# A change to a kernel

A Trainium2 kernel in raw Bass. Each change is traced through the code before it is run; then its result is given, and at the end why.

## The inputs

From the reference program:

~~~python
D_MODEL = 1024
BATCH = 1
SEQ = 512
DEPTH = 1
DEC_BATCH = 8
DEC_SEQ = 16
PAST_LEN = 1024
CHUNK = 64
GM_CHUNK = 128
GM_HEADS = 8
GM_HEAD_DIM = 128
GM_WIDTH = GM_HEADS * GM_HEAD_DIM
SSD_HEADS = 16
SSD_HEAD_DIM = 64
SSD_WIDTH = SSD_HEADS * SSD_HEAD_DIM
SSD_GROUPS = 2
SSD_STATE = 128
CONV_W = 4
CONV_DIM = SSD_WIDTH + 2 * SSD_GROUPS * SSD_STATE
D_MIX = GM_WIDTH + SSD_WIDTH
D_IN_PROJ = 2 * GM_WIDTH + SSD_WIDTH + CONV_DIM + SSD_HEADS
D_FF = 2816
N_MOD = 9
EPS = 1e-6
kernel_name = "hymba_gmlp_ssd_macaron_adaln_stream"
_drawn_inputs = setup_inputs
def setup_inputs(seed: int = 0) -> dict:
    key = jax.random.key(seed)
    ks = jax.random.split(key, 25)
    f32 = jnp.float32
    def nrm(k, shape, s):
        return jax.random.normal(k, shape, f32) * s
    dt0 = jnp.exp(jax.random.uniform(ks[17], (DEPTH, SSD_HEADS), f32, math.log(1e-3), math.log(1e-1)))
    return {
        "x_prompt": nrm(ks[0], (BATCH, SEQ, D_MODEL), 1.0),
        "x_sample": nrm(ks[1], (DEC_BATCH, DEC_SEQ, D_MODEL), 1.0),
        "state_ssm": nrm(ks[2], (DEPTH, DEC_BATCH, SSD_HEADS, SSD_HEAD_DIM, SSD_STATE), 0.1),
        "state_conv": nrm(ks[3], (DEPTH, DEC_BATCH, CONV_W - 1, CONV_DIM), 0.5),
        "c_prompt": nrm(ks[4], (BATCH, D_MODEL), 1.0),
        "c_sample": nrm(ks[5], (DEC_BATCH, D_MODEL), 1.0),
        "w_ada": nrm(ks[6], (DEPTH, D_MODEL, N_MOD * D_MODEL), 0.5 * D_MODEL ** -0.5),
        "b_ada": nrm(ks[7], (DEPTH, N_MOD * D_MODEL), 0.02),
        "norm_g": 1.0 + nrm(ks[8], (DEPTH, 3, D_MODEL), 0.02),
        "ffn_w1": nrm(ks[9], (DEPTH, 2, D_MODEL, 2 * D_FF), D_MODEL ** -0.5),
        "ffn_w2": nrm(ks[10], (DEPTH, 2, D_FF, D_MODEL), D_FF ** -0.5),
        "w_in": nrm(ks[11], (DEPTH, D_MODEL, D_IN_PROJ), D_MODEL ** -0.5),
        "gm_norm_g": 1.0 + nrm(ks[12], (DEPTH, GM_WIDTH), 0.02),
        "gm_ws": nrm(ks[13], (DEPTH, GM_HEADS, GM_CHUNK, GM_CHUNK), GM_CHUNK ** -0.5),
        "gm_b": 1.0 + nrm(ks[14], (DEPTH, GM_HEADS, GM_CHUNK), 0.02),
        "conv_w": nrm(ks[15], (DEPTH, CONV_W, CONV_DIM), CONV_W ** -0.5),
        "conv_b": nrm(ks[16], (DEPTH, CONV_DIM), 0.02),
        "dt_bias": dt0 + jnp.log(-jnp.expm1(-dt0)),
        "a_log": jnp.log(jax.random.uniform(ks[18], (DEPTH, SSD_HEADS), f32, 1.0, 16.0)),
        "d_skip": 1.0 + nrm(ks[19], (DEPTH, SSD_HEADS), 0.1),
        "ssd_norm_g": 1.0 + nrm(ks[20], (DEPTH, SSD_WIDTH), 0.02),
        "w_out": nrm(ks[21], (DEPTH, D_MIX, D_MODEL), D_MIX ** -0.5),
        "final_norm_g": 1.0 + nrm(ks[22], (D_MODEL,), 0.02),
        "w_ada_final": nrm(ks[23], (D_MODEL, 2 * D_MODEL), 0.5 * D_MODEL ** -0.5),
        "b_ada_final": nrm(ks[24], (2 * D_MODEL,), 0.02),
    }
def setup_inputs(seed=0):
    import zlib
    import numpy as np
    out = dict(_drawn_inputs(seed))
    spreads = {}
    factors = {'gm_norm_g': 8.398,
     'gm_b': 46.035,
     'd_skip': 5.295,
     'ssd_norm_g': 32.939,
     'final_norm_g': 2.875,
     'b_ada_final': 2.833}
    for name, (base, spread) in spreads.items():
        noise = np.random.default_rng([zlib.crc32(name.encode()), seed]).standard_normal(out[name].shape)
        drawn = base * np.exp(spread * noise) if base else spread * noise
        out[name] = __import__('jax').numpy.asarray(drawn.astype(out[name].dtype))
    for name, factor in factors.items():
        out[name] = (out[name] * factor).astype(out[name].dtype)
    return out
~~~

## The kernel

This version passes the check below. Parts that the changes do not touch are left out, as marked.

~~~python
from contextlib import ExitStack
import concourse.bass as bass
from concourse import mybir
F32 = mybir.dt.float32
F32R = mybir.dt.float32r
ACT = mybir.ActivationFunctionType
ALU = mybir.AluOpType
AX = mybir.AxisListType
P = 128
D_MODEL = 1024
SEQ = 512
DEC_BATCH = 8
DEC_SEQ = 16
TOK = SEQ + DEC_BATCH * DEC_SEQ
HALF = TOK // 2
BANK = 512
TT = TOK // P
ST = TT - 1
KD = D_MODEL // P
NSTR = 1 + DEC_BATCH
GRP = TOK // DEC_SEQ
D_FF = 2816
FF_TILES = D_FF // P
# ... lines 24 to 29 left out
HG = HEADS // SSD_G
# ... lines 31 to 39 left out
MODT = (N_MOD + 2) * KD
# ... lines 41 to 45 left out
CONV_N = PAD - (CONV_W - 1)
# ... lines 47 to 60 left out
def trunk_program(nc, x_prompt, x_sample, state_ssm, state_conv, c_prompt, c_sample, w_ada, b_ada, norm_g,
# ... lines 62 to 65 left out
    def sb(name, shape, dt=F32, stack=None):
        return (stack or top).enter_context(nc.sbuf_tensor(name, shape, dt))
    def ps(name, cols):
        return top.enter_context(nc.psum_tensor(name, [P, cols], F32))
    def sem(name):
        return top.enter_context(nc.semaphore(name))
    xT = sb("xT", [P, KD * TOK])
# ... lines 73 to 77 left out
    modc = sb("modc", [P, MODT, NSTR])
    gate = sb("gate", [P, 3, KD * GRP])
    par = sb("par", [P, N_PAR])
    ident = sb("ident", [P, P])
    ones_mean = sb("ones_mean", [P, P])
    ones = sb("ones", [P, P])
    upto = sb("upto", [P, 2, P])
    after = sb("after", [P, 2, P])
    stream_of = sb("stream_of", [P, DEC_BATCH])
    rT = sb("rT", [P, TOK])
    ssum = sb("ssum", [P, TOK])
    sq = sb("sq", [P, TOK])
    tmp = [sb(f"tmp{i}", [P, TOK]) for i in range(2)]
# ... lines 91 to 96 stand in the diff
    quadsum = sb("quadsum", [P, NSTR])
    vecs = sb("vecs", [P, 3, HEADS])
    reg = ExitStack()
    ada_raw = [sb(f"ada_raw{i}", [P, KD * ADA_COLS], stack=reg) for i in range(ADA_RING)]
    ada_row = [sb(f"ada_row{i}", [P, ADA_COLS], stack=reg) for i in range(2)]
    c_row = sb("c_row", [NSTR, D_MODEL], stack=reg)
    c_sil = sb("c_sil", [NSTR, D_MODEL], stack=reg)
# ... lines 104 to 152 left out
    gm_hi = sb("gm_hi", [P, KD * TOK], F32R, sub)
    gm_lo = sb("gm_lo", [P, KD * TOK], F32R, sub)
# ... lines 155 to 160 left out
    acc = [ps("acc0", 2 * BANK), ps("acc1", 2 * BANK)]
    pB = ps("pB", 2 * BANK)
    pC = ps("pC", 2 * BANK)
# ... lines 164 to 178 left out
    whi_done, wlo_done = sem("whi_done"), sem("wlo_done")
    unit_done = sem("unit_done")
    acc_free = [sem(f"acc_free{i}") for i in range(2)]
# ... lines 182 to 188 stand in the diff
    st_in, st_tr, st_done = sem("st_in"), sem("st_tr"), sem("st_done")
    dt_tr, dt_z_ready, dt_e_ready = sem("dt_tr"), sem("dt_z_ready"), sem("dt_e_ready")
    pad0_ready = sem("pad0_ready")
# ... lines 192 to 228 left out
    def half(t, h):
        return t[:, h * BANK:h * BANK + HALF]
    def half_of(ap, h):
        return ap[:, h * HALF:(h + 1) * HALF]
    def by_group(ap3):
        return ap3.rearrange("p h (g t) -> p h g t", t=DEC_SEQ)
    def by_stream(ap, n=DEC_SEQ):
        return ap.rearrange("p (b t) -> p b t", t=n)
# ... lines 237 to 256 left out
    U_DT = ffn_units
    U_X = U_DT + 1
    U_Z = U_X + CT
    U_V = U_Z + KD
    U_OG = U_V + 2 * KD
    U_OY = U_OG + KD
    U_F1 = U_OY + KD
# ... lines 264 to 280 left out
    class Steps:
        def __init__(self, eng, s):
            self.eng, self.s, self.n, self.i, self.start, self.per = eng, s, 0, None, 0, 0
        def done(self, ins):
            ins.then_inc(self.s, 1)
            self.n += 1
            v = self.n if self.i is None else self.i * self.per + (self.n - self.start * self.per)
            self.eng.wait_ge(self.s, v)
# ... lines 289 to 301 left out
    def after_first(i):
        return not isinstance(i, int) or i > 0
    def repeat_peeled(eng, stop, body, n):
        peel = n in (U_F0, U_F1)
        if peel:
            body(0)
        repeat(eng, None, 0, int(peel), stop, body)
    def evacuated(eng, n, i=0):
        eng.wait_ge(acc_free[n % 2], i + (n // 2 + 1))
    def all_evacuated(eng, p, n):
        eng.wait_ge(acc_free[p], (n + 1 - p) // 2)
    LAST_SQUARE = {1: 0, 3: 1, 4: 2}
    def wait(eng, s, v):
        if not isinstance(v, int) or v > 0:
            eng.wait_ge(s, v)
    block = top.enter_context(nc.Block())
    @block.sync
    def _(sp):
        def first_col(col):
            return col if isinstance(col, int) else sp.snap(col)
        def load_unit(n, i, rows, col):
            col = first_col(col)
            wait(sp, wlo_done, n - 1 + i * 2)
            k = unit_tiles(n, i)
            sp.dma_start(kxn(wraw[n % 2], k, P), rows[:, :, bass.ds(col, P)]).then_inc(w_in_sb[n % 2], 16)
        def load_chunk(i, m, src, m0):
            col = first_col(i * ADA_COLS + (m - m0) * ADA_COLS)
            wait(sp, ch_mm, i + m)
            sp.dma_start(kxn(sraw, KD, ADA_COLS), src[:, :, bass.ds(col, ADA_COLS)]).then_inc(s_in, 16)
        def load_ffn(u0, a):
            for part, kh in enumerate(PARTS):
                n, h0 = part_unit(u0, part), PART0[part]
                def pair(i, n=n, h0=h0, part=part, chunk=None, src=wada, m0=0):
                    if not isinstance(i, int) or n + i > U_F0:
                        load_unit(n, i, w1[a], i * P + h0 * P)
                        load_unit(n + 1, i, w1[a], i * P + (D_FF + h0 * P))
                    if chunk is not None:
# ... lines 339 to 366 left out
        sp.dma_start(c_row[1:NSTR, :], c_sample).then_inc(setup_in, 16)
# ... lines 368 to 408 left out
        for b in range(DEC_BATCH):
            r = slice(b * DEC_SEQ, (b + 1) * DEC_SEQ)
            sp.dma_start(wsb[r, :, r], ws_t[0:DEC_SEQ, :, 0:DEC_SEQ]).then_inc(ws_blk_in, 16)
# ... lines 412 to 420 left out
        for f in range(KD):
            sp.wait_ge(of_done, f + 1)
            cols = slice(f * P, (f + 1) * P)
            sp.dma_start(y_prompt[0].rearrange("(c p) d -> p c d", p=P)[:, :, cols],
                         y_row[:, 0:ST, cols]).then_inc(y_out, 16)
            sp.dma_start(y_sample.rearrange("b t d -> (b t) d")[:, cols], y_row[:, ST, cols]).then_inc(y_out, 16)
        sp.wait_ge(y_out, 2 * 16 * KD)
    @block.gpsimd
    def _(pool):
        st = Steps(pool, pool_step)
        def select(t, pattern, mult, base):
            st.done(nc.gpsimd.affine_select(out=t, in_=t, pattern=pattern, compare_op=ALU.is_ge, fill=0.0,
                                            base=base, channel_multiplier=mult))
        st.done(nc.gpsimd.memset(ident[:, :], 0.0))
        st.done(nc.gpsimd.affine_select(out=ident[:, :], in_=ident[:, :], pattern=[[-1, P]],
# ... lines 436 to 438 left out
        nc.gpsimd.memset(ones_mean[:, :], 1.0 / D_MODEL)
        nc.gpsimd.memset(upto[:, :, :], 1.0)
        nc.gpsimd.memset(after[:, :, :], 1.0)
        st.done(nc.gpsimd.memset(stream_of[:, :], 1.0))
        select(upto[:, :, :], [[0, 2], [1, P]], -1, 0)
        select(after[:, :, :], [[0, 2], [-1, P]], 1, -1)
        for t in (upto, after):
            v = t[:, 1, :].rearrange("p (b t) -> p b t", t=DEC_SEQ)
            select(v, [[-DEC_SEQ, DEC_BATCH], [0, DEC_SEQ]], 1, 0)
            select(v, [[DEC_SEQ, DEC_BATCH], [0, DEC_SEQ]], -1, DEC_SEQ - 1)
        select(stream_of[:, :], [[-DEC_SEQ, DEC_BATCH]], 1, 0)
# ... lines 450 to 470 stand in the diff
            nc.gpsimd.memset(xpad[i][:, 0:CONV_W - 1], 0.0).then_inc(pad0_ready, 1)
        norm_samples(1, lambda f: pool.wait_ge(hn_ready, KD + f + 1), 3 * KD, 4 * KD)
        pool.wait_ge(tail_done, 1)
# ... lines 474 to 482 left out
        def v_store(i):
            pool.wait_ge(vn_ready, i + 1)
            pool.dma_start(gm_v_sample[0].rearrange("b t d -> (b t) d")[:, bass.ds(i * P, P)],
                           xadd[:, ST * P:TT * P]).then_inc(v_out, 16)
# ... lines 487 to 491 left out
    def _(pe):
        mm = nc.tensor.matmul
        def unit(n, i, hi, lo, k_ready, ks=None):
            p, kt = n % 2, unit_tiles(n, i)
            wh, wl = kxn(whi[p], kt, P), kxn(wlo[p], kt, P)
            ks = range(kt) if ks is None else ks
            if ks[0] == 0:
                pe.wait_ge(wlo_done, i * 2 + (n + 1))
                wait(pe, acc_free[p], i + n // 2)
            for k in ks:
                k_ready(k)
                for t, (w, a) in enumerate(((wh, hi), (wh, lo), (wl, hi))):
                    for h in range(2):
                        last = mm(acc[p][:, h * BANK:h * BANK + HALF], w[:, k, :],
                                  a[:, k * TOK + h * HALF:k * TOK + (h + 1) * HALF],
                                  start=(k == 0 and t == 0), stop=(k == kt - 1 and t == 2))
            if ks[-1] == kt - 1:
                last.then_inc(unit_done, 1)
        def unit_by_halves(n, i, hi, lo, k_ready):
# ... lines 511 to 513 left out
            wait(pe, acc_free[p], i + n // 2)
            for h in range(2):
                for k in range(kt):
                    if h == 0:
                        k_ready(k)
                    for t, (w, a) in enumerate(((wh, hi), (wh, lo), (wl, hi))):
                        last = mm(half(acc[p], h), w[:, k, :], a[:, k * TOK + h * HALF:k * TOK + (h + 1) * HALF],
# ... lines 521 to 524 left out
        def two_units(n, k_ready):
            for k in range(KD):
                for d in range(2):
                    unit(n + d, 0, hn_hi, hn_lo, k_ready, ks=(k,))
        def hn_wait(m):
            return lambda k: pe.wait_ge(hn_ready, m * KD + k + 1)
        def mean_square(m):
# ... lines 532 to 546 stand in the diff
                last = nc.tensor.transpose(out[:, c * P:(c + 1) * P], src[:, c * P:(c + 1) * P], ident[:, :])
            return last
        pe.wait_ge(masks_done, 1)
        pe.wait_ge(c_silu, 1)
        for k in range(KD):
            last = mm(pB[:, k * NSTR:(k + 1) * NSTR], c_sil[0:NSTR, k * P:(k + 1) * P], ident[0:NSTR, 0:NSTR],
                      start=True, stop=True)
        last.then_inc(c_tr, 1)
        mm(pB[:, BANK:BANK + MODT], b_row[0:MODT, :], ident[0:MODT, 0:MODT], start=True, stop=True)
        mm(pB[:, BANK + P:BANK + P + N_PAR], p_row[0:N_PAR, :], ident[0:N_PAR, 0:N_PAR],
           start=True, stop=True).then_inc(par_tr, 1)
        for c in range(TT):
            pe.wait_ge(x_in[c], 16)
            wait(pe, xt_done, c - 1)
            for f in range(KD):
                last = nc.tensor.transpose(acc[c % 2][:, f * P:(f + 1) * P], x_row[c][:, f * P:(f + 1) * P],
                                           ident[:, :])
# ... lines 564 to 586 left out
        for m in range(ADA_FIRST + 1):
            if m == ADA_FIRST:
                mean_square(0)
            if m < ADA_FIRST:
                wait(pe, ch_row, m - 1)
                first_rows(m)
            if m:
                wait(pe, ch_sum, m - 2)
                chunk_cols(0, m - 1, (m - 1) % 2, ada_row[(m - 1) % 2])
        def ffn(u0, m, t0):
            first_one = u0 == U_F0
            for part, kh in enumerate(PARTS):
                n = part_unit(u0, part)
                def pair(i, n=n, chunk=None):
                    first_pair = not after_first(i) and n == u0
                    if first_pair:
                        two_units(n, hn_wait(m))
                    else:
                        unit(n, i, hn_hi, hn_lo, lambda k: None)
                    if chunk is not None:
                        chunk_rows(i, chunk, 0)
                    if not first_pair:
                        unit(n + 1, i, hn_hi, hn_lo, lambda k: None)
                    if chunk is not None:
                        pe.wait_ge(ch_sum, i + chunk)
                        chunk_cols(i, chunk, 0, srow)
                have, chunk = chunks_of(u0, part)
                if have:
                    repeat_peeled(pe, have, lambda i: pair(i, chunk=chunk), n)
                if have < kh:
                    repeat(pe, None, 0, have, kh, pair)
                def hid_wait(k, have=t0 + PART0[part], kh=kh):
                    if k in (0, kh - 1):
                        pe.wait_ge(hid_ready, have + (kh if k else kh - 1))
                def down(i, n=n + 2 * kh, part=part, final=False):
                    chunk = CH_DOWN[part] if first_one and part < 2 else None
                    unit(n, i, hid_hi, hid_lo, hid_wait)
                    if chunk is not None:
                        chunk_rows(i, chunk, 0)
                    if final:
                        unit_by_halves(n + 1, i, hid_hi, hid_lo, hid_wait)
                    else:
                        unit(n + 1, i, hid_hi, hid_lo, hid_wait)
                    if chunk is not None:
                        pe.wait_ge(ch_sum, i + chunk)
                        chunk_cols(i, chunk, 0, srow)
# ... lines 633 to 640 stand in the diff
                      start=True, stop=True)
        last.then_inc(st_tr, 1)
        two_units(U_DT, hn_wait(1))
        pe.wait_ge(st_done, 1)
        def conv_tr_tile(p, i, j, src=None):
            pe.wait_ge(xcv_ready, i * 2 + (j + 1))
            to_tokens(pB, tmp[p] if src is None else src, conv_tr_used, i * 2 + j).then_inc(conv_tr, 1)
        def x_pair(i):
            if after_first(i):
                unit(U_X, i, hn_hi, hn_lo, lambda k: None)
                conv_tr_tile(1, i, -1)
            unit(U_X + 1, i, hn_hi, hn_lo, lambda k: None)
            conv_tr_tile(0, i, 0)
        x_pair(0)
        evacuated(pe, U_DT)
        for c in range(TT):
            last = mm(pC[:, c * 32:(c + 1) * 32], sq[96:P, c * P:(c + 1) * P], ident[96:P, 96:P],
# ... lines 658 to 660 left out
        for j in range(XT_, CT):
            unit(U_X + j, 0, hn_hi, hn_lo, lambda k: None)
# ... lines 663 to 695 left out
        def seg(s):
            pe.wait_ge(wd_ready, s + 2)
            wait(pe, gexp_done, s)
# ... lines 699 to 702 left out
        def within(s):
            pe.wait_ge(g_ready, s + 1)
            wait(pe, y_done, s)
# ... lines 706 to 710 left out
        for s in range(ST * SSD_G):
# ... lines 712 to 717 left out
            def inner(k, s=s, c=c, g=g):
                if k == KD // 2:
# ... lines 720 to 722 left out
                    else:
                        wait(pe, hst_ready, s)
# ... lines 725 to 730 left out
        pe.wait_ge(hst_ready, ST * SSD_G)
        pe.wait_ge(gexp_done, ST * SSD_G)
# ... lines 733 to 735 left out
        def state_tr(j):
            pe.wait_ge(h0_in[j % H0_RING], 16 * (j // H0_RING + 1))
            wait(pe, h0T_ready, j)
# ... lines 739 to 746 left out
        for j in range(HP):
            g, jj = divmod(j, HP // SSD_G)
            pe.wait_ge(bblk_ready, g + 1)
            wait(pe, h1_ready, j)
# ... lines 751 to 759 left out
            if jj == 0 and g:
                pe.wait_ge(y_done, ST * SSD_G + g)
# ... lines 762 to 769 left out
        def y_tile(k):
# ... lines 771 to 774 left out
            wait(pe, yz_ready, k - 1)
# ... lines 776 to 778 left out
        def ws_tile(h):
            if h == 0:
                pe.wait_ge(yz_ready, KD)
                pe.wait_ge(ws_in, 16)
                pe.wait_ge(ws_blk_in, 16 * DEC_BATCH)
# ... lines 784 to 787 left out
        def mix(h):
            pe.wait_ge(vn_ready, h + 1)
            wait(pe, mix_used, h)
# ... lines 791 to 794 left out
        def vu(i):
            unit(U_V, i, hn_hi, hn_lo, lambda k: None)
            unit(U_V + 1, i, hn_hi, hn_lo, lambda k: mix(i - 1) if k == MIX_AT else None)
# ... lines 798 to 800 left out
        unit(U_V, 0, hn_hi, hn_lo, lambda k: y_tile(k - 1) if k else None)
        y_tile(KD - 1)
        pe.wait_ge(h1_ready, HP)
        unit(U_V + 1, 0, hn_hi, hn_lo, lambda k: ws_tile(k - 1) if k else None)
# ... lines 805 to 810 left out
        for d in range(2):
            unit(U_OG + d, 0, gm_hi, gm_lo, lambda k: pe.wait_ge(gm_ready, KD - 1), ks=range(KD - 1))
# ... lines 813 to 815 left out
        for d in range(2):
            unit(U_OG + d, 0, gm_hi, gm_lo, lambda k: None, ks=(KD - 1,))
        mean_square(2)
# ... lines 819 to 825 stand in the diff
            for d in range(2):
                unit(U_OY + d, i, hn_hi, hn_lo, lambda k: pe.wait_ge(yfm_split, k + 1))
        repeat(pe, None, 0, 0, KD // 2 - 1, oy)
# ... lines 829 to 836 stand in the diff
            pe.wait_ge(of_ready, f + 1)
            to_tokens(acc[f % 2], y_fm[f % 2], of_done, f - 1).then_inc(of_tr, 1)
    @block.scalar
    def _(act):
        st = Steps(act, act_step)
        A = nc.scalar.activation
        def hi(n, i=0):
            if isinstance(i, int) and n + 2 * i >= U_END:
                return
            p, w = n % 2, unit_tiles(n, i) * P
            act.wait_ge(w_in_sb[p], i * 16 + 16 * (n // 2 + 1))
            wait(act, unit_done, i * 2 + (n - 1))
            A(whi[p][:, 0:w], wraw[p][:, 0:w], ACT.Copy).then_inc(whi_done, 1)
# ... lines 850 to 859 stand in the diff
            act.wait_ge(xhalf_ready, LAST_SQUARE[m] + 1)
            A(half_of(sq, 0), half_of(tile(xT, KD - 1), 0), ACT.Square).then_inc(sqhalf_ready, 1)
            act.wait_ge(x_ready, ready)
            A(half_of(sq, 1), half_of(tile(xT, KD - 1), 1), ACT.Square).then_inc(sq_ready, 1)
        def norm(m, hn0, shift, dst=None):
            for f in range(KD):
                b = modc[:, shift + f, 0:1]
                if dst is None:
                    act.wait_ge(prod_ready, prod0[0] + f + 1)
                    A(hn_hi[:, f * TOK:f * TOK + SEQ], tmp[f % 2][:, 0:SEQ], ACT.Identity, bias=b)
                    act.wait_ge(tms_ready, tms0[0] + f + 1)
                    A(hn_hi[:, f * TOK + SEQ:(f + 1) * TOK], tms[f % 2][:, :], ACT.Copy).then_inc(nhi_ready, 1)
                else:
                    act.wait_ge(prod_ready, prod0[0] + f + 1)
                    wait(act, of_tr, f - 1)
                    A(dst[f % 2][:, 0:SEQ], tmp[f % 2][:, 0:SEQ], ACT.Identity, bias=b)
                    act.wait_ge(tms_ready, tms0[0] + f + 1)
                    A(dst[f % 2][:, SEQ:TOK], tms[f % 2][:, :], ACT.Copy).then_inc(of_ready, 1)
# ... lines 878 to 886 left out
        A(c_f32[:, :, 0:NSTR], c_cols, ACT.Copy).then_inc(c_used, 1)
        def copy_x(c):
            act.wait_ge(xt_tr, c + 1)
            A(xT[:, :].rearrange("p (f t) -> p f t", t=TOK)[:, :, c * P:(c + 1) * P],
              acc[c % 2][:, :].rearrange("p (f t) -> p f t", t=P), ACT.Copy).then_inc(xt_done, 1)
        def chunk_row(i, m, bank, row):
            act.wait_ge(ch_mm, i + (m + 1))
            A(row[:, :], ch_rows[bank], ACT.Copy).then_inc(ch_row, 1)
# ... lines 895 to 897 left out
        def first_square(f):
            wait(act, sq_added, f - 1)
            A(tmp[f % 2][:, :], tile(xT, f), ACT.Square).then_inc(sq_ready, 1)
        def first_row(m):
            wait(act, ch_tr, m - 1)
# ... lines 903 to 907 left out
                first_square(f)
            first_row(m - 1)
        hi(U_F0)
# ... lines 911 to 916 stand in the diff
            chunk_row(i, m, 0, srow)
        def ffn(u0, t0, squares):
            first_one = u0 == U_F0
            for part, kh in enumerate(PARTS):
                n = part_unit(u0, part)
                h0 = t0 + PART0[part]
                def pair(i, n=n, h0=h0, chunk=None):
                    if after_first(i) or n != u0:
                        hi(n + 1, i)
                    done(n, i)
                    wait(act, hid_ready, i + h0)
                    A(split2(silg[:, :]), halves(acc[n % 2]), ACT.Silu).then_inc(acc_free[n % 2], 1)
                    hi(n + 2, i)
                    if chunk is not None:
                        stream_row(i, chunk)
                    evacuated(act, n + 1, i)
                    A(tile(hid_hi, i), hidp[:, :], ACT.Copy).then_inc(hhi_ready, 1)
                have, chunk = chunks_of(u0, part)
                if have:
                    repeat_peeled(act, min(have, kh - 1), lambda i: pair(i, chunk=chunk), n)
                if have < kh - 1:
                    repeat(act, None, 0, have, kh - 1, pair)
                pair(kh - 1, chunk=chunk if have == kh else None)
                n += 2 * kh
                def down(i, n=n, last=(part == 2), part=part):
                    chunk = CH_DOWN[part] if first_one and part < 2 else None
                    for d in range(2):
                        hi(n + d + 1, i)
# ... lines 945 to 952 stand in the diff
                            act.wait_ge(x_ready, i * 2 + (x0[0] + d + 1))
                            act.wait_ge(sq_added, i * 2 + (squares + d))
                            A(sq[:, :], tile(xT, i * 2 + d), ACT.Square).then_inc(sq_ready, 1)
                if part == 2:
                    sqrt_table()
                repeat(act, None, 0, 0, KD // 2 - 1, down)
                down(KD // 2 - 1)
            x0[0] += KD
        x0 = [0]
        act.wait_ge(mod_ready, 1)
# ... lines 963 to 968 stand in the diff
        A(sq[96:P, :].rearrange("p (h x) -> p h x", h=2), halves(acc[U_DT % 2])[96:P], ACT.Copy
          ).then_inc(acc_free[U_DT % 2], 1)
        act.wait_ge(st_tr, 1)
        A(stT[:, :, :], pB[:, 0:CT * 24].rearrange("p (j r) -> p j r", r=24), ACT.Copy).then_inc(st_done, 1)
        def softplus():
            act.wait_ge(dt_z_ready, 1)
            st.done(A(dt_e[:, :], dt_z[:, :], ACT.Abs))
            st.done(A(dt_e[:, :], dt_e[:, :], ACT.Exp, scale=-1.0))
            A(dt_e[:, :], dt_e[:, :], ACT.Ln, bias=1.0).then_inc(dt_e_ready, 1)
        def xbc(n, i, j):
# ... lines 979 to 981 left out
            wait(act, conv_done, i * 2 + (j - 1))
            A(xpad[b][:, 3:3 + HALF], acc[p][:, 0:HALF], ACT.Copy)
            A(xpad[b][:, 3 + HALF:PAD_P], acc[p][:, BANK:BANK + SEQ - HALF], ACT.Copy)
            A(by_stream(xpad[b][:, PAD_P:PAD], PAD_S)[:, :, 3:PAD_S],
              by_stream(acc[p][:, BANK + SEQ - HALF:BANK + HALF]), ACT.Copy).then_inc(acc_free[p], 1)
            hi(n + 2, i)
            if isinstance(i, int) and j == DT_AT:
                softplus()
            act.wait_ge(conv_done, i * 2 + (j + 1))
            if j < XT_:
                dst = tmp[b]
                wait(act, conv_tr, i * 2 + (j - 1))
# ... lines 994 to 998 left out
        def conv_out(i, j):
# ... lines 1000 to 1004 left out
            A(dst, pB[:, 0:TOK].rearrange("p (c n) -> p c n", c=TT), ACT.Copy).then_inc(conv_tr_used, 1)
# ... lines 1006 to 1020 left out
        A(tail_row[:, 2 * BANK:CONV_DIM], pC[0:TAIL, 0:CONV_DIM - 2 * BANK], ACT.Copy).then_inc(tail_done, 1)
# ... lines 1022 to 1026 left out
        def decay(s):
            act.wait_ge(seg_done, s + 1)
            wait(act, y_mm, s)
            A(gd[:, :, :].rearrange("p a b -> p (a b)"), pB[:, :], ACT.Exp).then_inc(gexp_done, 1)
        def silu_z(j):
            n = U_Z + j
            done(n)
            A(split2(tile(zs, j)), halves(acc[n % 2]), ACT.Silu).then_inc(acc_free[n % 2], 1)
        for s in range(ST * SSD_G):
            decay(s)
            silu_z(s)
            if s + 2 < KD:
                hi(U_Z + s + 2)
        hi(U_V)
        act.wait_ge(hout_tr, 1)
        for q in range(2):
            A(hout[q], pB[:, q * BANK:(q + 1) * BANK], ACT.Copy).then_inc(hout_ready, 1)
        for j in range(HP):
            act.wait_ge(h0_tr, j + 1)
            wait(act, ys_mm, j)
            A(h0T[:, :, :].rearrange("p a b -> p (a b)"), acc_h0[:, :], ACT.Copy).then_inc(h0T_ready, 1)
            if j < SSD_G:
                decay(ST * SSD_G + j)
        def v_stats(h):
            act.wait_ge(vc_ready, h + 1)
            A(sq[:, :], tmp[1][:, :], ACT.Square).then_inc(vsq_ready, 1)
            act.wait_ge(vvar_ready, h + 1)
            A(stat[:, 3, :], stat[:, 2, :], ACT.Sqrt, bias=eps_t[:, 0:1], scale=1.0 / P).then_inc(vstd_ready, 1)
        def gm_hi_part(h):
            act.wait_ge(gmp_ready, h + 1)
            A(tile(gm_hi, h), gmp[:, :], ACT.Copy).then_inc(gmhi_ready, 1)
        def vu(i):
            first = not after_first(i)
            hi(U_V + 1, i)
            if first:
                for j in range(KD):
                    act.wait_ge(yz_ready, j + 1)
                    wait(act, sq_added, 2 * KD + j)
                    A(sq[:, :].rearrange("p (c n) -> p c n", c=TT), ytm3[:, :, j * P:(j + 1) * P], ACT.Square
                      ).then_inc(sq_ready, 1)
            else:
                v_stats(i - 1)
            done(U_V, i)
            wait(act, vt_tr, i)
            A(split2(tmp[0][:, :]), halves(acc[U_V % 2]), ACT.Gelu_apprx_tanh).then_inc(acc_free[U_V % 2], 1)
            hi(U_V + 2, i)
# ... lines 1073 to 1078 left out
            A(split2(gu[:, :]), halves(acc[(U_V + 1) % 2]), ACT.Gelu_apprx_tanh).then_inc(acc_free[(U_V + 1) % 2], 1)
        vu(0)
        vu(1)
        repeat(act, None, 0, 2, KD, vu)
        hi(U_OG + 1)
        v_stats(KD - 1)
        gm_hi_part(KD - 1)
# ... lines 1086 to 1091 stand in the diff
            if f % 2:
                hi(U_OG + f // 2 + 4)
        for u in (8, 9):
            hi(U_OG + u)
# ... lines 1096 to 1103 stand in the diff
                continue
            act.wait_ge(x_ready, x0[0] + f + 1)
# ... lines 1106 to 1114 stand in the diff
    def _(dve):
        V = nc.vector
        st = Steps(dve, dve_step)
        def lo(n, i=0):
            if isinstance(i, int) and n + 2 * i >= U_END:
                return
            p, w = n % 2, unit_tiles(n, i) * P
            dve.wait_ge(whi_done, i * 2 + (n + 1))
            V.tensor_tensor(out=wlo[p][:, 0:w], in0=wraw[p][:, 0:w], in1=whi[p][:, 0:w].bitcast(F32),
                            op=ALU.subtract).then_inc(wlo_done, 1)
        def done(n, i=0):
            dve.wait_ge(unit_done, i * 2 + (n + 1))
        def add_gated(n, i, f, q, count_x):
            done(n, i)
            g = by_group(split2(xadd[:, :]))
            V.tensor_tensor(out=g, in0=by_group(halves(acc[n % 2])), in1=mod40(q, f), op=ALU.mult
                            ).then_inc(acc_free[n % 2], 1)
            evacuated(dve, n, i)
            x = tile(xT, f)
            ins = V.tensor_tensor(out=x, in0=x, in1=xadd[:, :], op=ALU.add)
            if count_x:
                ins.then_inc(x_ready, 1)
            else:
                st.done(ins)
        def add_gated_by_halves(m, n, q):
            x = tile(xT, KD - 1)
            for h in range(2):
                if h == 0:
                    dve.wait_ge(half_done, LAST_SQUARE[m] + 1)
                else:
                    done(n)
                g = half_of(xadd, h).rearrange("p (g t) -> p g t", t=DEC_SEQ)
                ins = V.tensor_tensor(out=g, in0=half(acc[n % 2], h).rearrange("p (g t) -> p g t", t=DEC_SEQ),
                                      in1=mod40(q, KD - 1)[:, h], op=ALU.mult)
                if h == 0:
                    st.done(ins)
                else:
                    ins.then_inc(acc_free[n % 2], 1)
# ... lines 1153 to 1169 stand in the diff
                V.scalar_tensor_tensor(out=tmp[f % 2][:, 0:SEQ], in0=xT[:, f * TOK:f * TOK + SEQ],
                                       scalar=modc[:, scale + f, 0:1], in1=rT[:, 0:SEQ],
                                       op0=ALU.mult, op1=ALU.mult).then_inc(prod_ready, 1)
# ... lines 1173 to 1179 stand in the diff
                    prod(f + 1)
                if not to_hn and f:
                    result(f - 1)
# ... lines 1183 to 1185 left out
                a, b, c = f * TOK, f * TOK + SEQ, (f + 1) * TOK
                V.scalar_tensor_tensor(out=hn_lo[:, a:b], in0=tmp[f % 2][:, 0:SEQ], scalar=modc[:, shift + f, 0:1],
                                       in1=hn_hi[:, a:b].bitcast(F32), op0=ALU.add, op1=ALU.subtract)
# ... lines 1189 to 1194 left out
        st.done(V.tensor_copy(par[:, :], pB[:, BANK + P:BANK + P + N_PAR]))
        V.tensor_reduce(out=quadsum[:, :], in_=ident[:, :].rearrange("p (q c) -> p c q", c=QUAD)[:, 0:NSTR, :],
                        axis=AX.X, op=ALU.add).then_inc(quads_done, 1)
        st.done(V.memset(ssum[:, :], 0.0))
        def chunk_sum(i, m, bank):
            dve.wait_ge(ch_tr, i + (m + 1))
            b = b_col[:, bass.ds(i * 2 + 2 * m, 2)].unsqueeze(2).broadcast_to([P, 2, NSTR])
# ... lines 1202 to 1204 left out
        for m in range(1, ADA_FIRST, 2):
# ... lines 1206 to 1208 left out
            for f in (m - 1, m):
                if f:
                    dve.wait_ge(sq_added, f)
# ... lines 1212 to 1231 left out
        def ffn(u0, q, t0, sq0):
            first_one = u0 == U_F0
            for part, kh in enumerate(PARTS):
                n = part_unit(u0, part)
                h0 = t0 + PART0[part]
                def pair(i, n=n, h0=h0, chunk=None):
# ... lines 1238 to 1242 left out
                    wait(dve, hid_ready, i + h0)
                    V.tensor_tensor(out=split2(hidp[:, :]), in0=split2(silg[:, :]), in1=halves(acc[(n + 1) % 2]),
                                    op=ALU.mult).then_inc(acc_free[(n + 1) % 2], 1)
# ... lines 1246 to 1260 left out
                if first_one and part == 2:
# ... lines 1262 to 1264 left out
                    for row, scale in ((R_NORM + KD, 4 * KD), (R_NORM + 2 * KD, 7 * KD)):
                        ins = norm_scale(row, scale)
                    ins.then_inc(mod_ready, 1)
                if not first_one and part == 0:
                    dve.wait_ge(ch_sum, ADA_ALL)
                    norm_scale(R_FINAL, 10 * KD).then_inc(mod_ready, 1)
                last = part == 2
# ... lines 1272 to 1281 stand in the diff
                    if chunk is not None:
                        chunk_sum(i, chunk, 0)
                repeat(dve, st, 0 if last else 2, 0, KD // 2 - 1, down)
# ... lines 1285 to 1287 left out
        ffn(U_F0, 0, 0, KD)
        r_of(1)
        lo(U_DT + 1)
        norm(1, 3 * KD, 4 * KD)
        dve.wait_ge(st_done, 1)
        def xbc(n, i, j):
            b = j % 2
            V.tensor_copy(by_stream(xpad[b][:, PAD_P:PAD], PAD_S)[:, :, 0:3],
# ... lines 1296 to 1298 left out
            V.tensor_copy(t[:, 0:3], xpad[b][:, SEQ:PAD_P])
            st.done(V.tensor_copy(t[:, 3:TAIL].rearrange("p (b k) -> p b k", k=3),
                                  by_stream(xpad[b][:, PAD_P:PAD], PAD_S)[:, :, DEC_SEQ:PAD_S]))
            wait(dve, xcv_ready, i * 2 + j)
# ... lines 1303 to 1305 left out
            for k in range(1, CONV_W):
                ins = V.scalar_tensor_tensor(out=cacc[:, 0:CONV_N], in0=xpad[b][:, k:k + CONV_N], scalar=w[k],
# ... lines 1308 to 1310 left out
            ins.then_inc(conv_done, 1)
# ... lines 1312 to 1322 left out
        for j in range(XT_, CT):
            if j == DT_AT:
                dve.wait_ge(dt_tr, 1)
                V.tensor_tensor(out=by_tile(dt_z),
                                in0=pC[:, 0:TT * 32].rearrange("p (c h) -> p c h", h=32)[:, :, 16:32],
                                in1=per_head[0], op=ALU.add).then_inc(dt_z_ready, 1)
# ... lines 1329 to 1341 left out
        def make_wd(s):
            c, g, h0, x = parts(s)
            wait(dve, seg_done, s)
# ... lines 1345 to 1347 left out
        def make_xdt(s):
            c, g, h0, x = parts(s)
            wait(dve, y_mm, s)
            st.done(V.tensor_tensor(out=heads(xdt), in0=heads(x), in1=wide(dt_v[:, h0:h0 + HG]), op=ALU.mult))
            V.tensor_tensor(out=heads(xds), in0=heads(xdt), in1=wide(expo[:, 1, h0:h0 + HG]), op=ALU.mult)
        def make_g(s):
            c, g, h0, x = parts(s)
            dve.wait_ge(gexp_done, s + 1)
            V.tensor_tensor(out=gd[:, :, :], in0=gd[:, :, :], in1=cbm[:, s, :].unsqueeze(1).broadcast_to([P, HG, P]),
                            op=ALU.mult).then_inc(g_ready, 1)
            wait(dve, y_done, s)
            ins = V.tensor_tensor(out=heads(yt2), in0=heads(x), in1=wide(vecs[:, 2, g * HG:(g + 1) * HG]),
# ... lines 1360 to 1362 left out
        def add_before(s):
            c, g, h0, x = parts(s)
            V.tensor_tensor(out=heads(yt1), in0=heads(pC[:, BANK:2 * BANK]), in1=wide(expo[:, 0, h0:h0 + HG]),
                            op=ALU.mult).then_inc(yo_used, 1)
            dve.wait_ge(yo_used, s + 1 - SSD_G)
            st.done(V.tensor_tensor(out=yt2, in0=yt2, in1=yt1, op=ALU.add))
        def add_within(s):
            c, g, h0, x = parts(s)
            dve.wait_ge(y_mm, s + 1)
            V.tensor_tensor(out=x, in0=yt2, in1=pC[:, 0:BANK], op=ALU.add).then_inc(y_done, 1)
# ... lines 1373 to 1383 left out
        for s in range(ST * SSD_G):
            c, g, h0, x = parts(s)
            wait(dve, st_mm, s)
# ... lines 1387 to 1401 left out
            if c:
                V.tensor_tensor(out=hs, in0=hs, in1=pC[:, BANK:2 * BANK], op=ALU.add).then_inc(hst_ready, 1)
            else:
                V.tensor_copy(hs, pC[:, BANK:2 * BANK]).then_inc(hst_ready, 1)
# ... lines 1406 to 1411 left out
        def make_cblk(g):
# ... lines 1413 to 1417 left out
            V.tensor_copy(hst[:, n:n + DEC_SEQ], C[:, P - DEC_SEQ:P]).then_inc(cblk_ready, 1)
# ... lines 1419 to 1455 left out
        for j in range(KD):
            dve.wait_ge(yt_tr, j + 1)
            V.tensor_tensor(out=ytm3[:, :, j * P:(j + 1) * P],
                            in0=(pB, pC)[j % 2][:, 0:TOK].rearrange("p (c n) -> p c n", c=TT),
                            in1=zs3[:, j, :, :], op=ALU.mult).then_inc(yz_ready, 1)
# ... lines 1461 to 1473 left out
        def v_norm(h, between=None):
# ... lines 1475 to 1489 left out
            wait(dve, v_out, h * 16)
            wait(dve, mix_mm, h)
            st.done(V.tensor_tensor(out=vn, in0=vc, in1=stat[:, 0, :].unsqueeze(2).broadcast_to([P, TT, P]), op=ALU.mult))
            V.tensor_tensor(out=vn, in0=vn, in1=gm_g[:, bass.ds(h * P, P)].unsqueeze(1).broadcast_to([P, TT, P]),
                            op=ALU.mult).then_inc(vn_ready, 1)
        def gm_out(h):
            bias = gm_bias[:, bass.ds(h * P, P)]
# ... lines 1497 to 1505 left out
            V.tensor_tensor(out=gmp[:, :], in0=gmp[:, :], in1=gu[:, :], op=ALU.mult).then_inc(gmp_ready, 1)
# ... lines 1507 to 1519 left out
        add_gated(U_OG, 0, 0, 1, False)
        lo(U_OG + 3)
        add_gated(U_OG + 1, 0, 1, 1, False)
        r_of(2)
        dve.wait_ge(rinv_ready, 3)
        for f in range(KD):
            wait(dve, yfm_split, f - 1)
            if f == 1:
                st.done(V.memset(ssum[:, :], 0.0))
            v3 = tmp[f % 2][:, :].rearrange("p (c n) -> p c n", c=TT)
            V.scalar_tensor_tensor(out=v3, in0=ytm3[:, :, f * P:(f + 1) * P], scalar=par[:, R_SSDN + f:R_SSDN + f + 1],
                                   in1=rT[:, :].rearrange("p (c n) -> p c n", c=TT), op0=ALU.mult, op1=ALU.mult
# ... lines 1532 to 1535 left out
            if f % 2:
                u = f // 2 + 2
                lo(U_OG + u + 2)
                add_gated(U_OG + u, 0, u, 1, False)
        for u in (6, 7):
# ... lines 1541 to 1551 stand in the diff
        lo(U_F1 + 1)
        norm(3, 6 * KD, 7 * KD)
        ffn(U_F1, 2, FF_TILES, 4 * KD)
        r_of(4)
        dve.wait_ge(mod_ready, 3)
        def result(f):
            dve.wait_ge(of_tr, f + 1)
            V.tensor_copy(y_row[:, :, f * P:(f + 1) * P], acc[f % 2][:, 0:TOK].rearrange("p (c n) -> p c n", c=TT)
# ... lines 1560 to 1566 left out
_OUTPUTS = (("y_prompt", (1, SEQ, D_MODEL)), ("y_sample", (DEC_BATCH, DEC_SEQ, D_MODEL)),
            ("ssm_prompt", (1, 1, HEADS, HDIM, NSTATE)), ("conv_prompt", (1, 1, CONV_W - 1, CONV_DIM)),
            ("ssm_sample", (1, DEC_BATCH, HEADS, HDIM, NSTATE)),
            ("conv_sample", (1, DEC_BATCH, CONV_W - 1, CONV_DIM)),
            ("gm_v_sample", (1, DEC_BATCH, DEC_SEQ, D_MODEL)))
# ... lines 1572 to 1586 left out
~~~

## The check

Each version is built for the chip and then run in the instruction-level simulator with its race detector on. The run must end, and the outputs must be finite and agree with the reference within bounds. A version can fail by a data race, a semaphore race, a deadlock, NaN or inf, wrong values, a read of memory that it has not written, or a refusal by the build. The simulator fills memory that was never written with NaN and refuses most reads of bytes that still belong to an earlier tile.

## Change 1, to the kernel above

~~~diff
--- before.py
+++ after.py
@@ -91,6 +91,7 @@
     tms = [sb(f"tms{i}", [P, P]) for i in range(2)]
     xadd = sb("xadd", [P, TOK])
     eps_t = sb("eps_t", [P, 1])
+    rcol = sb("rcol", [P, TT])
     warm = sb("warm", [P, 1])
     b_col = sb("b_col", [P, MODT])
     c_f32 = sb("c_f32", [P, KD, QUAD])
@@ -182,7 +183,9 @@
     x_ready = sem("x_ready")
     hhi_ready, hid_ready = sem("hhi_ready"), sem("hid_ready")
     sq_ready, sq_added = sem("sq_ready"), sem("sq_added")
-    rms_mm, rms_sqrt, rinv_ready = sem("rms_mm"), sem("rms_sqrt"), sem("rinv_ready")
+    rms_mm, rms_sqrt, rcol_ready, r_tr, rinv_ready = (
+        sem("rms_mm"), sem("rms_sqrt"), sem("rcol_ready"), sem("r_tr"), sem("rinv_ready"))
+    rs_ready, ssum_zero = sem("rs_ready"), sem("ssum_zero")
     half_done, xhalf_ready, sqhalf_ready = sem("half_done"), sem("xhalf_ready"), sem("sqhalf_ready")
     prod_ready, tms_ready = sem("prod_ready"), sem("tms_ready")
     nhi_ready, hn_ready = sem("nhi_ready"), sem("hn_ready")
@@ -450,21 +453,23 @@
         select(stream_of[:, :], [[DEC_SEQ, DEC_BATCH]], -1, DEC_SEQ - 1)
         nc.gpsimd.memset(eps_t[:, :], EPS).then_inc(masks_done, 1)
         def norm_samples(m, used0, shift, scale):
-            pool.wait_ge(rinv_ready, m + 1)
+            pool.wait_ge(rms_mm, m + 1)
+            if m != 4:
+                nc.gpsimd.memset(ssum[:, :], 0.0).then_inc(ssum_zero, 1)
             pool.wait_ge(mod_ready, (1, 2, 2, 2, 3)[m])
             for f in range(KD):
                 t = tms[f % 2]
                 if f >= 2:
                     used0(f - 2)
                 tv = by_stream(t[:, :])
-                st.done(nc.gpsimd.tensor_tensor(out=t[:, :], in0=xT[:, f * TOK + SEQ:(f + 1) * TOK],
-                                                in1=rT[:, SEQ:TOK], op=ALU.mult))
-                for op, q in ((ALU.mult, scale), (ALU.add, shift)):
-                    v = modc[:, q + f, 1:NSTR].unsqueeze(2).broadcast_to([P, DEC_BATCH, DEC_SEQ])
-                    ins = nc.gpsimd.tensor_tensor(out=tv, in0=tv, in1=v, op=op)
-                    if op == ALU.mult:
-                        st.done(ins)
-                ins.then_inc(tms_ready, 1)
+                per_stream = [modc[:, q + f, 1:NSTR].unsqueeze(2).broadcast_to([P, DEC_BATCH, DEC_SEQ])
+                              for q in (scale, shift)]
+                st.done(nc.gpsimd.tensor_tensor(out=tv, in0=by_stream(xT[:, f * TOK + SEQ:(f + 1) * TOK]),
+                                                in1=per_stream[0], op=ALU.mult))
+                if f == 0:
+                    pool.wait_ge(rs_ready, m + 1)
+                st.done(nc.gpsimd.tensor_tensor(out=t[:, :], in0=t[:, :], in1=rT[:, SEQ:TOK], op=ALU.mult))
+                nc.gpsimd.tensor_tensor(out=tv, in0=tv, in1=per_stream[1], op=ALU.add).then_inc(tms_ready, 1)
         norm_samples(0, lambda f: pool.wait_ge(hn_ready, f + 1), 0, KD)
         pool.wait_ge(unit_done, U_DT)
         for i in range(2):
@@ -532,15 +537,24 @@
             out = acc[0] if m == 0 else pC
             j = LAST_SQUARE.get(m)
             pe.wait_ge(sq_added, (m + 1) * KD - (j is not None))
-            for h in range(2):
-                last = mm(half(out, h), ones_mean[:, :], half_of(ssum, h), start=True, stop=(j is None))
-                if j is None:
-                    last.then_inc(rms_mm, 1)
+            for c in range(TT):
+                last = mm(out[:, c:c + 1], ssum[:, c * P:(c + 1) * P], ones_mean[:, 0:1],
+                          start=(c == 0), stop=(j is None and c == ST))
             if j is not None:
-                pe.wait_ge(sqhalf_ready, j + 1)
-                mm(half(out, 0), ones_mean[:, :], half_of(sq, 0), start=False, stop=True).then_inc(rms_mm, 1)
-                pe.wait_ge(sq_ready, (m + 1) * KD)
-                mm(half(out, 1), ones_mean[:, :], half_of(sq, 1), start=False, stop=True).then_inc(rms_mm, 1)
+                for c in range(TT):
+                    if c == 0:
+                        pe.wait_ge(sqhalf_ready, j + 1)
+                    elif c == HALF // P:
+                        pe.wait_ge(sq_ready, (m + 1) * KD)
+                    last = mm(out[:, c:c + 1], sq[:, c * P:(c + 1) * P], ones_mean[:, 0:1], start=False, stop=(c == ST))
+            last.then_inc(rms_mm, 1)
+        def spread_r(m):
+            pe.wait_ge(rcol_ready, m + 1)
+            for c in (ST, *range(ST)):
+                last = nc.tensor.transpose(pC[:, c * P:(c + 1) * P], rcol[:, c:c + 1].broadcast_to([P, P]), ident[:, :])
+                if c == ST:
+                    last.then_inc(r_tr, 1)
+            last.then_inc(r_tr, 1)
         def to_tokens(out, src, used, v):
             wait(pe, used, v)
             for c in range(TT):
@@ -633,8 +647,10 @@
                 repeat(pe, None, 0, 0, KD // 2 - (part == 2), down)
                 if part == 2:
                     down(KD // 2 - 1, final=True)
+        spread_r(0)
         ffn(U_F0, 0, 0)
         mean_square(1)
+        spread_r(1)
         pe.wait_ge(st_in, 16)
         for j in range(CT):
             last = mm(pB[:, j * 24:(j + 1) * 24], st_row[0:24, j * P:(j + 1) * P], ident[0:24, 0:24],
@@ -819,7 +835,7 @@
         def og(i):
             for d in range(2):
                 unit(U_OG + d, i, gm_hi, gm_lo, lambda k: None)
-        unit(U_OG + 2, 0, gm_hi, gm_lo, lambda k: None)
+        unit(U_OG + 2, 0, gm_hi, gm_lo, lambda k: spread_r(2) if k == 6 else None)
         unit(U_OG + 3, 0, gm_hi, gm_lo, lambda k: None)
         repeat(pe, None, 0, 2, KD // 2, og)
         def oy(i):
@@ -829,8 +845,10 @@
         unit(U_OY + KD - 2, 0, hn_hi, hn_lo, lambda k: None)
         unit_by_halves(U_OY + KD - 1, 0, hn_hi, hn_lo, lambda k: None)
         mean_square(3)
+        spread_r(3)
         ffn(U_F1, 2, FF_TILES)
         mean_square(4)
+        spread_r(4)
         for f in range(KD):
             if f < 2:
                 all_evacuated(pe, f, U_END)
@@ -850,10 +868,13 @@
         def done(n, i=0):
             act.wait_ge(unit_done, i * 2 + (n + 1))
         def rms_root(m):
-            for h in range(2):
-                act.wait_ge(rms_mm, 2 * m + h + 1)
-                A(half_of(rT, h), half(acc[0] if m == 0 else pC, h), ACT.Sqrt, bias=eps_t[:, 0:1]
-                  ).then_inc(rms_sqrt, 1)
+            act.wait_ge(rms_mm, m + 1)
+            A(rcol[:, :], (acc[0] if m == 0 else pC)[:, 0:TT], ACT.Sqrt, bias=eps_t[:, 0:1]).then_inc(rms_sqrt, 1)
+        def copy_r(m):
+            act.wait_ge(r_tr, 2 * m + 1)
+            A(rT[:, SEQ:TOK], pC[:, SEQ:TOK], ACT.Copy).then_inc(rs_ready, 1)
+            act.wait_ge(r_tr, 2 * m + 2)
+            A(rT[:, 0:SEQ], pC[:, 0:SEQ], ACT.Copy).then_inc(rinv_ready, 1)
         def sqrt_table():
             A(warm[:, :], eps_t[:, :], ACT.Sqrt)
         def last_square(m, ready):
@@ -911,6 +932,7 @@
         rms_root(0)
         hi(U_F0 + 1)
         first_row(ADA_FIRST - 1)
+        copy_r(0)
         def stream_row(i, m):
             if not (isinstance(i, int) and m == ADA_FIRST):
                 act.wait_ge(ch_tr, i + m)
@@ -945,8 +967,6 @@
                         if d == 0 and chunk is not None:
                             stream_row(i, chunk)
                         if last and d and isinstance(i, int):
-                            hi(n + 3, i)
-                        if last and d and isinstance(i, int):
                             act.wait_ge(sq_added, i * 2 + (squares + d))
                             last_square(1 if first_one else 4, i * 2 + (x0[0] + d + 1))
                         elif last:
@@ -963,6 +983,8 @@
         norm(0, 0, 0)
         ffn(U_F0, 0, KD)
         rms_root(1)
+        hi(U_DT + 1)
+        copy_r(1)
         act.wait_ge(mod_ready, 2)
         norm(1, 0, 3 * KD)
         done(U_DT)
@@ -1086,6 +1108,7 @@
         hi(U_OG + 2)
         hi(U_OG + 3)
         rms_root(2)
+        copy_r(2)
         for f in range(KD):
             act.wait_ge(yp_ready, f + 1)
             A(tile(hn_hi, f), tmp[f % 2][:, :], ACT.Copy).then_inc(yhi_ready, 1)
@@ -1096,8 +1119,6 @@
         for f in range(KD):
             if f:
                 hi(U_OY + f + 1)
-            if f == KD - 1:
-                hi(U_F1 + 1)
             wait(act, sq_added, 3 * KD + f)
             if f == KD - 1:
                 last_square(3, x0[0] + f + 1)
@@ -1106,9 +1127,12 @@
             A(sq[:, :], tile(xT, f), ACT.Square).then_inc(sq_ready, 1)
         x0[0] += KD
         rms_root(3)
+        hi(U_F1 + 1)
+        copy_r(3)
         norm(3, 0, 6 * KD)
         ffn(U_F1, FF_TILES, 4 * KD)
         rms_root(4)
+        copy_r(4)
         act.wait_ge(mod_ready, 3)
         norm(4, 0, 9 * KD, y_fm)
     @block.vector
@@ -1153,17 +1177,14 @@
                     evacuated(dve, n)
                 ins = V.tensor_tensor(out=half_of(x, h), in0=half_of(x, h), in1=half_of(xadd, h), op=ALU.add)
                 ins.then_inc(xhalf_ready if h == 0 else x_ready, 1)
+                if h == 0:
+                    lo(n + 1)
         def add_square(k, square=sq):
             dve.wait_ge(sq_ready, k + 1)
             V.tensor_tensor(out=ssum[:, :], in0=ssum[:, :], in1=square[:, :], op=ALU.add).then_inc(sq_added, 1)
         def r_of(m):
-            for h in range(2):
-                dve.wait_ge(rms_sqrt, 2 * m + h + 1)
-                ins = V.reciprocal(out=half_of(rT, h), in_=half_of(rT, h))
-                if h:
-                    ins.then_inc(rinv_ready, 1)
-                elif m in LAST_SQUARE:
-                    ins.then_inc(sq_added, 1)
+            dve.wait_ge(rms_sqrt, m + 1)
+            V.reciprocal(out=rcol[:, :], in_=rcol[:, :]).then_inc(rcol_ready, 1)
         def norm(m, shift, scale, to_hn=True):
             dve.wait_ge(rinv_ready, m + 1)
             def prod(f):
@@ -1173,7 +1194,7 @@
             prod(0)
             for f in range(KD):
                 if f == 1 and to_hn:
-                    st.done(V.memset(ssum[:, :], 0.0))
+                    dve.wait_ge(ssum_zero, (1, 2, 0, 3)[m])
                 if f + 1 < KD:
                     if f >= 1:
                         dve.wait_ge(*((hn_ready, nhi0[0] + f) if to_hn else (of_ready, f)))
@@ -1272,10 +1293,10 @@
                 def down(i, n=n, last=last, part=part):
                     chunk = CH_DOWN[part] if first_one and part < 2 else None
                     for d in range(2):
-                        lo(n + d + 1, i)
                         if last and d and isinstance(i, int):
                             add_gated_by_halves(1 if first_one else 4, n + d + 2 * i, q)
                             continue
+                        lo(n + d + 1, i)
                         add_gated(n + d, i, i * 2 + d, q, last)
                         if last:
                             add_square(i * 2 + (sq0 + d))
@@ -1541,11 +1562,11 @@
             lo(U_OG + u + 2)
             add_gated(U_OG + u, 0, u, 1, False)
         for f in range(KD):
-            if f:
-                lo(U_OY + f + 1)
             if f == KD - 1:
                 add_gated_by_halves(3, U_OY + f, 1)
                 continue
+            if f:
+                lo(U_OY + f + 1)
             add_gated(U_OY + f, 0, f, 1, True)
             add_square(3 * KD + f)
         r_of(3)
~~~

### Trace

1. The hunks, in order.
   - New SBUF buffer `rcol` [P, 5] fp32 (20 bytes per partition).
   - New semaphores `rcol_ready`, `r_tr`, `rs_ready`, `ssum_zero`.
   - GpSimd `norm_samples`: waits `rms_mm`, zeroes `ssum` except at m=4, multiplies by scale first, waits `rs_ready`, then multiplies by `rT`.
   - PE `mean_square`: five one-column matmuls into `acc[0]` or `pC`, one `rms_mm` per m. New `spread_r`: five transposes into `pC`.
   - PE calls `spread_r(0..4)`; number 2 sits inside unit U_OG+2 at k == 6.
   - ACT `rms_root` writes `rcol`; new `copy_r` writes `rT`. The `hi(n + 3, i)` and `hi(U_F1 + 1)` calls move behind `rms_root`.
   - DVE `add_gated_by_halves` gains `lo(n + 1)`; `r_of` works on `rcol` and increments only `rcol_ready`; `norm` waits `ssum_zero` instead of a memset; the `lo` calls in `down` and in the OY loop move.

2. `rcol` and its operands. ACT writes all [128, 5] before `rms_sqrt`; DVE inverts in place after that wait; PE reads after `rcol_ready`. The ACT read of `pC[:, 0:TT]` follows `rms_mm`. All bytes are written before their first read. Each transpose has input element [q, p] = rcol[q, c], so its output row p holds the value of token q in column q, on every partition, which is what `rT` needs. These steps close.

3. Does `start=(c == 0)` lose columns 1 to 4? The Trainium skill's PSUM page says that a `first_mm` matmul clears the bits over the bank and that a later one overwrites where the bit is clear. So columns 1..4 overwrite, and the `sq` matmuls with start=False then add. Columns 0 and 1 read tokens 0..255, inside the first half of 320. Column 2 reads 256..383 and so needs the second half; the wait at c == `HALF // P` = 2 is `sq_ready` >= (m+1)*8. Closed.

4. Do PE and ACT meet in a `pC` bank during the spread? Tile c=4 writes columns 512..639, bank 1, and signals `r_tr` = 2m+1. Tiles 0..3 write columns 0..511, bank 0, and signal 2m+2. ACT copies bank 1 after the first signal and bank 0 after the second, so they are in different banks. The mean-square columns in bank 0 are read by ACT before `rms_sqrt`, hence before `rcol_ready`. Whether chunk columns use `pC` around `spread_r(0)` depends on lines left out.

5. `ssum`. The GpSimd memset follows `rms_mm` >= m+1, which follows the last PE read. `ssum_zero` is incremented at m = 0, 1, 3, giving 1, 2, 3, and DVE waits (1, 2, 0, 3)[m] at f == 1, before the next `add_square`. For m=2 the memset in the `f == 1` line of the SSD loop stays. Closed.

6. The weight splits. In the final down of the first FFN the call is `add_gated_by_halves(1, U_DT-1, q)`, so `lo(n + 1)` is `lo(U_DT)`, and `hi(U_DT)` comes from ACT `hi(n + d + 1, i)` at d=1, ahead of `last_square`. Then `hi(U_DT + 1)` runs after `rms_root(1)`, and DVE `lo(U_DT + 1)` after `r_of(1)`, whose only wait is `rms_sqrt`. PE needs neither before `spread_r(1)`. No cycle. For m=3, `lo(U_F1)` and `hi(U_F1 + 1)` follow the same pattern.

7. `spread_r(2)` inside U_OG+2. It waits for `rcol_ready` 3, from DVE `r_of(2)`, which stands after `add_gated(U_OG)`, `lo(U_OG + 3)` and `add_gated(U_OG + 1)`. Those need U_OG and U_OG+1 done and `hi(U_OG + 3)`, all ahead of U_OG+2's completion. No cycle by itself.

8. The removed block in `r_of` held one more increment: `elif m in LAST_SQUARE: ins.then_inc(sq_added, 1)`. What relied on it? For m = 1, 3, 4 the last square has no `add_square`, because PE adds `sq` itself; DVE says `continue` after `add_gated_by_halves`. That increment stood for the eighth add. The new `r_of` has only `rcol_ready`. No added line increments `sq_added`; the only printed one left is in `add_square`.

9. Count by hand. After the m=0 squares: 8. First FFN, part 2: i = 0, 1, 2 give d=0 and d=1, six adds; i = 3 gives d=0 one add, and d=1 takes the halves path. Total 15. `mean_square(1)` waits 2*8 - 1 = 15 and passes; ACT `last_square` is guarded by `sq_added` >= 3*2 + (8 + 1) = 15 and passes. Formerly `r_of(1)` raised it to 16; now it stays at 15.

10. Next waits on it. ACT `vu(0)` has `wait(act, sq_added, 2 * KD + j)`, at j = 0 a wait for 16, before it writes `sq` and increments `sq_ready`. The value is 15. The next increment must come from an `add_square(16)`, which waits `sq_ready` >= 17. Squares so far: 8 for m=0 and 8 for m=1, so `sq_ready` is 16, and the 17th comes only from the blocked ACT instruction. ACT waits for DVE and DVE for ACT.

11. Could a left-out line supply the missing count? The passing ACT code guards each rewrite of `sq` with exactly the number of adds so far: i*2 + (squares + d) in the FFN and 16 + j in `vu`. An extra hidden increment would have let ACT overwrite `sq` before its add in the version that passed, a race. So the old total at this point was 16, including the one from `r_of(1)`. Independently, `mean_square(2)` has `j` None and waits for 24, while 15 + 8 gives 23, so that wait would also fail.

12. Does a race come sooner? `rT` is rewritten by `copy_r(1)` after ACT has taken all `prod_ready` and `tms_ready` of m=0, so its readers are finished. GpSimd's early read of `xT` follows `rms_mm`, hence the squares and the `x_ready` before them. `tms` reuse keeps `used0`. Nothing printed before `vu(0)` shows an unordered pair; the left-out chunk lines are the residual doubt.

13. Weighing. The lost `sq_added` increment is certain on every schedule: ACT stops at `sq_added` >= 16 with 15 posted, and DVE and PE follow it. The column matmuls, the spread, the zeroing and the moved splits hold up. The forecast is a hang in the gated-MLP/SSD section, before any output is complete.

Verdict before the run: it deadlocks (chance of passing: 4 in 100).

### Result

The version deadlocked.

~~~text
DeadlockException: Deadlock detected!
simulate(): machine quiescent with 53 timeline(s) still parked — deadlock:
  core 0 I-3683: parked on SemWait { wait: SyncWait { sync_type: semaphore, id: 202, ant_name: Some("yz_ready"), wait_mode: sem_ge_imm, wait_value: Some(3), wait_reg: None }, receive_overhead_ns: 29 }
  core 0 I-3701: parked on DeviceA
~~~

## Trying a fix

Steps 8 to 10 found it: `sq_added` stays at 15, `vu(0)` needs 16. I-3683's `yz_ready` wait for 3 likely follows from that stall; I-3701's line is cut. `r_of` must again supply the eighth count, on DVE after `rms_sqrt`, for m = 1, 3, 4.

~~~diff
--- before.py
+++ after.py
@@ -1185,5 +1185,10 @@
         def r_of(m):
             dve.wait_ge(rms_sqrt, m + 1)
-            V.reciprocal(out=rcol[:, :], in_=rcol[:, :]).then_inc(rcol_ready, 1)
+            for a, b in ((0, ST), (ST, TT)):
+                ins = V.reciprocal(out=rcol[:, a:b], in_=rcol[:, a:b])
+                if b == TT:
+                    ins.then_inc(rcol_ready, 1)
+                elif m in LAST_SQUARE:
+                    ins.then_inc(sq_added, 1)
         def norm(m, shift, scale, to_hn=True):
             dve.wait_ge(rinv_ready, m + 1)
~~~

With the count restored, `sq_added` reaches 16 before `vu(0)`, 24 for `mean_square(2)`, 31 and then 32 around `r_of(3)`, and 39 for `mean_square(4)`. The increment follows `rms_sqrt`, so PE has finished reading `sq`. `rcol_ready` sits on the second reciprocal, as `rinv_ready` sat on the second half before. The remaining risk is the part never reached: `spread_r(2)` inside its unit and the later spreads in `pC`. Their printed orders close, so a pass is likely. Chance of passing: 86 in 100.

The patched version passed the check.

The run confirms the count: the patched version, not run on a chip, passed. The patch cures the fault, restoring the increment on DVE after `rms_sqrt`; it gives up no part of the change, only adds a second reciprocal. "`r_of` must again supply" is too strong: lowering the later waits would also do, and no printed wait needs the m = 4 count. The `yz_ready` reading guessed at left-out lines, and the eight adds behind the 24 for `mean_square(2)` are in left-out lines too.

## Why change 1 failed

The rule is the code's own: a `wait_ge` must be reachable from the increments that remain. Before the change `r_of`, for m = 1, 3 and 4, put `sq_added` on its first half's reciprocal, after `rms_sqrt` and so after PE's read of the half of `sq` it covered; that kept the absolute waits on multiples of `KD` reachable. A chip would hang too, since the semaphore never reaches 16.

The trace in hindsight. Steps 8 to 10 decided it: the lost increment, the count of 15 and the wait for 16. Step 11's "each rewrite of `sq`" is too wide: the printed copy into `sq[96:P, :]` after `done(U_DT)` and the square in `v_stats` have no wait on `sq_added` of their own.

Step 13's "before any output is complete" is unsupported: `hout` and `tail_row` are copied ahead of `vu(0)`, and their stores are in left-out lines. Step 10's `add_square(16)` in the SSD section, and step 11's dismissal of a hidden increment, also rest on left-out lines; the deadlock and the pass support both. Step 5's claim for m = 3 rests on a left-out `norm_samples` call.

The passing run, which keeps the spread, zeroing and moved splits, settles the doubts of steps 4, 7 and 12 for the simulator. Step 11's second fault, the wait for 24 against 23, is gone in the patched version: the restored count brings 24.

To carry over. When a rewrite removes an instruction that carried a semaphore increment, recount that semaphore and compare every later absolute wait on every engine, including counts based on multiples such as `2 * KD`.
